# A change to a kernel

A Trainium2 kernel in raw Bass. Each change is traced through the code before it is run; then its result is given, and at the end why.

## The inputs

From the reference program:

~~~python
D_MODEL = 1024
BATCH = 1
SEQ = 1024
DEPTH = 1
PLE_DIM = 256
EXPAND = 2
D_MIX = EXPAND * D_MODEL
D_HGRN = D_MIX // 2
D_FOX = D_MIX - D_HGRN
HGRN_HEAD_DIM = 128
HGRN_HEADS = D_HGRN // HGRN_HEAD_DIM
FOX_HEAD_DIM = 64
FOX_HEADS = D_FOX // FOX_HEAD_DIM
HGRN_CHUNK = 32
FOX_BLOCK = 128
NORM_EPS = 1e-6
D_IN = 4 * D_HGRN + 4 * D_FOX + FOX_HEADS
SPLIT_POINTS = tuple(D_HGRN * j for j in range(1, 5)) + tuple(4 * D_HGRN + D_FOX * j for j in range(1, 5))
DEPTH_2 = 2
GRID_W = 64
CTX_LEN = 256
N_MIXERS = 2
HEAD_DIM = 64
N_HEADS = D_MODEL // HEAD_DIM
A_KV_HEADS = 4
A_GROUPS = N_HEADS // A_KV_HEADS
A_WINDOW = 128
A_BLOCK = 128
A_INNER = N_HEADS * HEAD_DIM
A_KV_DIM = A_KV_HEADS * HEAD_DIM
A_IN_DIM = 2 * A_INNER + 2 * A_KV_DIM
B_KH_MAX = 8
B_KW = 16
B_QW = 16
B_REG_W = 2 * B_KW
B_INNER = N_HEADS * HEAD_DIM
B_IN_DIM = 4 * B_INNER
ROPE_BASE = 10000.0
LN_EPS = 1e-5
NEG_INF = -1e30
DEEPNORM_ALPHA = (2.0 * DEPTH_2) ** 0.25
N_LAYERS_B = DEPTH_2 // 2
def setup_inputs(seed=0):
    out = dict(first_inputs(seed))
    for name, value in second_inputs(seed + 1).items():
        if name != "x":
            out[name + "_2"] = value
    return out
def setup_inputs(seed=0):
    import zlib
    import numpy as np
    out = dict(_drawn_inputs(seed))
    spreads = {}
    factors = {'b_ada_2': 8.0, 'a_sink_2': 45.56, 'b_rel_bias_2': 4.457, 'ctx_2': 2.828}
    for name, (base, spread) in spreads.items():
        noise = np.random.default_rng([zlib.crc32(name.encode()), seed]).standard_normal(out[name].shape)
        drawn = base * np.exp(spread * noise) if base else spread * noise
        out[name] = __import__('jax').numpy.asarray(drawn.astype(out[name].dtype))
    for name, factor in factors.items():
        out[name] = (out[name] * factor).astype(out[name].dtype)
    return out
~~~

## The kernel

This version passes the check below. Parts that the changes do not touch are left out, as marked.

~~~python
from contextlib import ExitStack
import numpy as np
import concourse.bass as bass
from concourse import mybir
F32 = mybir.dt.float32
F32R = mybir.dt.float32r
ALU = mybir.AluOpType
ACT = mybir.ActivationFunctionType
AX = mybir.AxisListType.X
ds = bass.ds
P = 128
T = 1024
D = 1024
C = 256
TC = T + C
KT = D // P
CH = 512
PLE = 256
HG = 8
PAIRS = 8
HD = 64
HGRN_CHUNK = 32
LEVELS = 7
# ... lines 24 to 29 left out
V_NORM, V_GN, V_FINAL, V_LNG, V_LNB, V_BADA, V_LB, V_END = 0, 8, 16, 24, 40, 56, 104, 112
K_ID, K_TRI, K_WIN, K_COL, K_ROW, K_END = 0, 128, 256, 256 + 640, 256 + 640 + 64, 256 + 640 + 64 + 10
U_HGRN = 0
U_FZ = U_HGRN + 4 * HG
# ... lines 34 to 43 left out
def build_program(nc, a):
    ctx = ExitStack()
    def sb(name, shape, dt=F32, at=None):
        return (at or ctx).enter_context(nc.sbuf_tensor(name, shape, dt))
    def sem(name):
        return ctx.enter_context(nc.semaphore(name))
    with ctx:
        ps = ctx.enter_context(nc.psum_tensor("ps", [P, 8 * CH], F32))
        def bank(b, n=1):
            return ps[:, b * CH:(b + n) * CH]
        h_dram = nc.dram_tensor("residual", [KT, P, TC], F32).ap()
        y_dram = nc.dram_tensor("y_parts", [2, 17, P, TC], F32).ap()
        consts = sb("consts", [P, K_END])
        vecs = sb("vecs", [P, V_END])
        ident = consts[:, K_ID:K_ID + P]
# ... lines 59 to 64 left out
        small = sb("small", [P, 8])
# ... lines 66 to 75 left out
        w_ready = sem("w_ready")
        w_used = sem("w_used")
# ... lines 78 to 83 left out
        u_hi = sb("u_hi", [P, KT, T], F32R, block1)
        u_lo = sb("u_lo", [P, KT, T], F32R, block1)
        u_ready = sem("u_ready")
        def token_means(pe, src, cols, b, k, n=KT):
# ... lines 88 to 109 left out
        def project(pe, n, slot, hi, lo, chunks, done, tiles=range(KT), first=0, start=True, stop=True, last=True,
                    ready=None, tiles_outer=False, late=None):
            pe.wait_ge(w_ready, n + 1)
            steps = [(c, i) for c in range(len(chunks)) for i in range(len(tiles))]
            if tiles_outer:
                steps.sort(key=lambda s: s[1])
            for c, i in steps:
                cols, out, waits = chunks[c]
                if i == 0:
                    for s, v in waits:
                        pe.wait_ge(s, v)
                if ready and (c == 0):
                    pe.wait_ge(*ready(i))
                if late and c == 1 and i == len(tiles) - 1:
                    pe.wait_ge(*late)
                for p, (w, u) in enumerate(((whi, hi), (whi, lo), (wlo, hi))):
                    mm = pe.matmul(out, w(slot, tiles[i]), u[:, first + i, cols],
                                   start=start and i == 0 and p == 0,
                                   stop=stop and i == len(tiles) - 1 and p == 2)
                if i == len(tiles) - 1:
                    mm.then_inc(w_used if last and c == len(chunks) - 1 else done, 1)
# ... lines 131 to 182 left out
        def norm1_dve(dve):
# ... lines 184 to 191 left out
            def low(k):
                dve.wait_ge(n1_hi, k + 1)
                dve.tensor_tensor(u_lo[:, k, :], x_sb[:, k, :], u_hi[:, k, :].bitcast(F32),
                                  ALU.subtract).then_inc(u_ready, 1)
            for k in range(KT):
                dve.scalar_tensor_tensor(x_sb[:, k, :], x_sb[:, k, :], vecs[:, V_NORM + k:V_NORM + k + 1],
                                         bank(6, 2), ALU.mult, ALU.mult).then_inc(n1_scaled, 1)
# ... lines 199 to 201 left out
        ph2 = ctx.enter_context(ExitStack())
        hgrn_masks = sb("hgrn_masks", [P, 2, T], at=ph2)
        z_f = sb("z_f", [P, T], at=ph2)
        t_a = sb("t_a", [P, T], at=ph2)
        t_g = sb("t_g", [P, T], at=ph2)
        k_t = sb("k_t", [P, T], at=ph2)
        q_t = sb("q_t", [P, T], at=ph2)
        i_t = sb("i_t", [P, T], at=ph2)
        b32 = sb("b32", [P, T], at=ph2)
        b128 = sb("b128", [P, T], at=ph2)
        off = sb("off", [P, 8, 4], at=ph2)
        tile_decay = sb("tile_decay", [P, 8], at=ph2)
        lev = sb("lev", [P, LEVELS, T], at=ph2)
        q_in = sb("q_in", [P, T], at=ph2)
        k_out = sb("k_out", [P, T], at=ph2)
# ... lines 217 to 229 stand in the diff
        ph2.close()
        h_chunk = sem("h_chunk")
        h_z = sem("h_z")
        h_t2 = sem("h_t2")
        h_k = sem("h_k")
        h_q = sem("h_q")
        h_it = sem("h_it")
        h_tr = sem("h_tr")
        h_tok = sem("h_tok")
        h_e = sem("h_e")
        h_x = sem("h_x")
        h_kout = sem("h_kout")
        h_ops = sem("h_ops")
        h_sg = sem("h_sg")
        h_lv = sem("h_lv")
        h_sc = sem("h_sc")
        h_acc = sem("h_acc")
        h_ds = sem("h_ds")
        h_s = sem("h_s")
        h_o = sem("h_o")
        h_sd = sem("h_sd")
# ... lines 251 to 385 stand in the diff
            dve.drain()
            dve.tensor_tensor(lnom[:], lnom[:], ssq[:], ALU.mult)
            dve.drain()
            dve.tensor_tensor(lnom[:], lnom[:], lnom[:], ALU.subtract)
# ... lines 390 to 491 stand in the diff
                self.NB, self.NA, self.NH = len(blocks), 2 * len(blocks), len(halves)
                self.silu = sb(f"{name}_silu", [P, q_cols], at=area)
                self.y = sb(f"{name}_y", [P, q_cols], at=area)
                self.q2 = [sb(f"{name}_q2_{i}", [P, q_cols], F32R, area) for i in range(2)]
# ... lines 496 to 516 left out
            def plan(self, ahead):
# ... lines 518 to 520 left out
                def add(group, eng, cost):
# ... lines 522 to 527 left out
                def value():
                    g = waiting.pop(0)
                    self.steps.append(("V", g))
                    _, u, _, c1 = self.groups[g]
# ... lines 532 to 707 left out
        class Flow:
# ... lines 709 to 794 left out
            def plan(self, before, turns, final, tables, last_fill):
# ... lines 796 to 798 left out
                FULL = 3 * KT
# ... lines 800 to 1078 left out
            def spill(self, act, it, cols):
                act.wait_ge(self.lo_done, self.y_parts(it, cols))
                done = self.spilled_early if cols in self.early else self.spilled
                for part, src in ((0, self.y_hi[:].bitcast(F32)), (1, self.y[:])):
                    act.dma_start(y_dram[part, self.y_index(it), :, cols], src[:, cols]).then_inc(done, 16)
# ... lines 1084 to 1088 left out
            def dve(self, dve, steps, start, masks, evacuate, load):
                for step in steps:
# ... lines 1091 to 1140 left out
                    elif step[0] == "O":
                        _, it, seg, seg_n = step
# ... lines 1143 to 1151 left out
                    elif step[0] == "Y":
                        _, it, cols = step
# ... lines 1154 to 1157 left out
                    elif step[0] == "D":
                        _, it, cols = step
                        y = self.y[:, cols]
                        dve.wait_ge(self.hi_done, self.y_parts(it, cols))
                        dve.tensor_tensor(y, y, self.y_hi[:, cols].bitcast(F32),
                                          ALU.subtract).then_inc(self.lo_done, 1)
# ... lines 1164 to 1180 left out
        fb = sb("fb", [16, 1], at=ph3)
        nf_b = sb("nf_b", [P, 2, T], at=ph3)
        nf_tri = sb("nf_tri", [P, 2, T], at=ph3)
        nf = nf_tri[:, 0, :]
        nf_t = nf_tri[:, 1, :]
# ... lines 1186 to 1191 left out
        nf_loaded = sem("nf_loaded")
        cond_set = sem("cond_set")
        cond_loaded = sem("cond_loaded")
        ada_loaded = [sem(f"ada_loaded{i}") for i in range(4)]
# ... lines 1196 to 1215 stand in the diff
            nc.scalar.activation(nf[r], nf[r], ACT.Ln, bias=1.0).then_inc(fz_act, 1)
        def fz_store(act):
            act.wait_ge(fz_done, 1)
# ... lines 1219 to 1225 stand in the diff
            r = slice(0, 16)
            dve.scalar_tensor_tensor(nf_t[r], nf_t[r], 0.0, nf[r], ALU.min, ALU.subtract)
            dve.drain()
            dve.tensor_tensor_scan(nf[r], nf_b[r, 0, :], nf_t[r], 0.0, ALU.mult, ALU.subtract)
            dve.drain().then_inc(fz_done, 1)
        def fox_units(it, kinds):
            return [(kind, it, U_FOX + 4 * it + "QKVG".index(kind), [(0, CH), (CH, CH)]) for kind in kinds]
        fox.plan(fox_units(0, "QK"),
                 [fox_units(it, "VG") + (fox_units(it + 1, "QK") if it + 1 < PAIRS else []) for it in range(PAIRS)],
# ... lines 1235 to 1241 stand in the diff
                fox.pe(pe, steps, flow, lambda s: [])
        def fox_act(act):
            def evacuate(act, ch):
                src, cols = fox.projected(ch), slice(ch["c0"], ch["c0"] + ch["n"])
                if ch["kind"] == "Q":
                    act.wait_ge(fox.scored, ch["scored"])
                    nc.scalar.activation(fox.q_hi[:, cols], src, ACT.Copy, scale=HD ** -0.5).then_inc(fox.high_out, 1)
                elif ch["kind"] == "K":
                    act.wait_ge(fox.scored, ch["scored"])
                    nc.scalar.copy(fox.k_hi[0][:, cols], src).then_inc(fox.high_out, 1)
                elif ch["kind"] == "V":
                    nc.scalar.copy(fox.vt[:, cols], src).then_inc(fox.act_out, 1)
                else:
                    nc.scalar.copy(fox.silu[:, cols], src).then_inc(fox.act_out, 1)
            def load(act, it, scores):
                if it == PAIRS:
                    return
                act.wait_ge(fox.shifted, scores)
# ... lines 1260 to 1269 left out
        def fox_dve(dve):
            def evacuate(dve, ch):
                src, cols = fox.projected(ch), slice(ch["c0"], ch["c0"] + ch["n"])
                if ch["kind"] == "Q":
                    dve.wait_ge(fox.high_out, ch["out"][1])
                    dve.scalar_tensor_tensor(fox.q_lo[:, cols], src, HD ** -0.5, fox.q_hi[:, cols].bitcast(F32),
                                             ALU.mult, ALU.subtract).then_inc(fox.dve_out, 1)
# ... lines 1277 to 1288 left out
            def masks(it, s, hd):
                w, l0 = s["blk"]["width"], s["blk"]["pieces"][s["piece"]]["l0"]
                full, end = min(w - P, l0 + CH), min(w, l0 + CH)
# ... lines 1292 to 1348 left out
        def two_chunks(b, waits):
            return [(slice(c * CH, c * CH + CH), bank(b + c), waits if c == 0 else []) for c in range(2)]
        def modulation(dve, l):
# ... lines 1352 to 1362 left out
            dve.tensor_scalar(mod_g[:, l], adv[:, 24 * l + 8:24 * l + 16, :], 1.0, None, ALU.add)
# ... lines 1364 to 1366 left out
            if l == 0:
                dve.tensor_copy(mod_shift[:, 0], adv[:, 0:8, :])
                dve.tensor_tensor(mod_g[:, 0, :, 0], mod_g[:, 0, :, 0], vecs[:, V_FINAL:V_FINAL + KT], ALU.mult)
            else:
                dve.tensor_tensor(mod_shift[:, 1], mod_g[:, 1], ln_b, ALU.mult)
                dve.drain()
                dve.tensor_tensor(mod_shift[:, 1], mod_shift[:, 1], adv[:, 24:32, :], ALU.add)
                dve.tensor_tensor(mod_g[:, 1], mod_g[:, 1], vecs[:, V_LNG:V_LNG + KT].unsqueeze(2)
                                  .broadcast_to([P, KT, 2]), ALU.mult)
# ... lines 1376 to 1382 stand in the diff
                                 ).then_inc(y4_loaded[0], 16)
        def out1_pe(pe):
            with pe.Fori(0, 2) as i:
                for r in range(2):
                    pe.wait_ge(y4_loaded[r], 16 * 16)
                    for m in range(4):
                        free = [(o_added, i * (m + 1))] + fox.free(2 * m) + fox.free(2 * m + 1)
                        project(pe, i * 8 + (U_OUT + 4 * r + m), m % 2, *y_parts[r],
                                two_chunks(2 * m, [] if r else free), o_chunk, start=r == 0, stop=r == 1)
        def out1_act(act):
            for s, v in fox.quiet():
                act.wait_ge(s, v)
            for i in range(2):
                act.dma_start(cond[:, i, :], a["cond"][i:i + 1, :].broadcast_to([P, D])).then_inc(cond_loaded, 16)
            def load_pair(p):
                if p >= 16:
                    act.wait_ge(w_used, U_OUT + 12)
# ... lines 1400 to 1406 left out
            nc.scalar.activation(cond.rearrange("p a t -> p (a t)"), cond.rearrange("p a t -> p (a t)"),
                                 ACT.Silu).then_inc(cond_set, 1)
# ... lines 1409 to 1428 left out
        def out1_dve(dve):
            dve.wait_ge(cond_set, 1)
            for what, n in OUT1_ORDER:
                if what == "pair":
                    dve.wait_ge(ada_loaded[n % 4], 16 * (n // 4 + 1))
                    for j in range(2):
                        w = ada_pair(n)[:, j, :]
                        for i, out in ((0, x_in[:, 1, :]), (1, w if n < 16 else x_in[:, 1, :])):
                            if i == 0 or n >= 16:
                                dve.drain()
                            ins = dve.tensor_tensor_reduce(out, w, cond[:, i, :], 1.0, small[:, 0:1], ALU.mult, ALU.add,
# ... lines 1440 to 1591 left out
                def ready(k):
                    return (self.y_first, 32 * (KT - 1) * (self.l + 1)) if k < KT - 1 else (
                        (self.y_early, 32 * len(mixer.early)) if self.by_parts else last)
# ... lines 1595 to 1699 left out
            def ready(self, k):
                return self.lo_set, self.base + k + 1
# ... lines 1702 to 1767 left out
                def unit(i, b, waits):
                    project(pe, j * 10 + (U_A + i), i % 2, mod_a.hi, mod_a.lo,
                            layer_a.span(b, waits, [mod_a.ctx_ready()]), wa.chunk, ready=mod_a.ready)
# ... lines 1771 to 1974 left out
        def store_b(act):
            for k in range(KT):
                act.wait_ge(layer_b.normed, KT + k + 1)
                nc.scalar.activation(layer_b.h[:, k, :], layer_b.h[:, k, :], ACT.Identity,
                                     bias=vecs[:, V_LNB + KT + k:V_LNB + KT + k + 1])
# ... lines 1980 to 1984 left out
        def _(sp):
            for i in range(4):
                sp.dma_start(x_sb[:, 2 * i:2 * i + 2, :], a["x_t"][:, 2 * i:2 * i + 2, :]).then_inc(x_loaded[i], 16)
            stream_loads(sp)
            sp.dma_start(vecs[:], a["vecs"]).then_inc(loaded, 16)
            sp.dma_start(consts[:], a["consts"]).then_inc(loaded, 16)
# ... lines 1991 to 1998 left out
        def _(pool):
            stream_splits(pool)
        @block.scalar
        def _(act):
# ... lines 2003 to 2018 left out
            nb_act(act)
            layer_b.act(act, nb)
            store_b(act)
        @block.tensor
# ... lines 2023 to 2029 stand in the diff
            gate_pe(pe)
            norm4_pe(pe)
            wa_pe(pe)
            layer_a.pe(pe, wa)
# ... lines 2034 to 2036 left out
        def _(dve):
# ... lines 2038 to 2059 left out
    cols = w[:, c0:c0 + width]
    if cols.shape[1] < width:
        cols = np.concatenate([cols, np.zeros((w.shape[0], width - cols.shape[1]), w.dtype)], 1)
# ... lines 2063 to 2091 left out
    for lv in range(LEVELS):
        H = 1 << lv
# ... lines 2094 to 2117 left out
    for part in range(4):
# ... lines 2119 to 2123 left out
    vecs = np.concatenate([_tiles(norm_w[0]), _tiles(hgrn_gn[0]), _tiles(final_norm_w),
                           _tiles(ln_g_2.reshape(-1)), _tiles(ln_b_2.reshape(-1)), _tiles(b_ada_2.reshape(-1)),
                           _tiles(hgrn_lb_logits[0])], 1)
# ... lines 2127 to 2153 left out
~~~

## The check

Each version is built for the chip and then run in the instruction-level simulator with its race detector on. The run must end, and the outputs must be finite and agree with the reference within bounds. A version can fail by a data race, a semaphore race, a deadlock, NaN or inf, wrong values, a read of memory that it has not written, or a refusal by the build. The simulator fills memory that was never written with NaN and refuses most reads of bytes that still belong to an earlier tile. The race detector takes semaphore waits and drains, with what follows from them, as order. Queue order serves between TensorE's matmuls and transposes, except in the row-tile case below; on another engine it does not order a compute instruction's write after an earlier compute instruction's read, whatever the distance. It also counts as data races, when nothing orders them, two engines on one PSUM bank and 32-partition quadrant, reads included; two matmuls from different row tiles of one tiling mode into one bank and quadrant; and two Pool instructions in which different Q7 cores both read or both write the same 16 partitions, the cores being counted from each operand's start partition. A wait on an engine's compute instruction covers its earlier compute instructions. Most reads of SBUF or PSUM bytes last written under another tensor's name are refused, padding included.

## Change 1, to the kernel above

~~~diff
--- before.py
+++ after.py
@@ -217,13 +217,12 @@
         k_tok = sb("k_tok", [P, 8, P], at=ph2)
         i_tok = sb("i_tok", [P, 8, P], at=ph2)
         scores = sb("scores", [P, 8, P], at=ph2)
-        pairs = z_f[:].rearrange("p (s t) -> p s t", s=2)
-        states = b32[:].rearrange("p (j t) -> p j t", t=P)
+        pairs = sb("pairs", [P, 2, CH], at=ph2)
+        states = sb("states", [P, 8, P], at=ph2)
         silu_h = sb("silu_h", [P, T], at=ph2)
         o_n = sb("o_n", [P, T], at=ph2)
         ssq = sb("ssq", [P, 8], at=ph2)
         rs8 = sb("rs8", [P, 8], at=ph2)
-        head_vec = sb("head_vec", [P, 4], at=ph2)
         lnom = sb("lnom", [P, 8], at=ph2)
         yh_hi = sb("yh_hi", [P, T], F32R, ph2)
         yh_lo = sb("yh_lo", [P, T], F32R, ph2)
@@ -251,135 +250,212 @@
         h_on = sem("h_on")
         h_yt = sem("h_yt")
         h_y = sem("h_y")
-        h_start = sem("h_start")
+        h_evac = sem("h_evac")
         h_hi = sem("h_hi")
         h_lo = sem("h_lo")
         h_spill = sem("h_spill")
         lb_set = sem("lb_set")
         lb_exp = sem("lb_exp")
+        def projections_of(pe, chunks, chunk_done, evacuated, hi, lo, ready):
+            for ch in chunks:
+                if ch["c"] == 0:
+                    pe.wait_ge(w_ready, ch["unit"] + 1)
+                if ch["seq"] >= 2:
+                    pe.wait_ge(evacuated, ch["seq"] - 1)
+                b, slot = ch["seq"] % 2 * CH, ch["unit"] % 2
+                for k in range(KT):
+                    if ch["seq"] == 0:
+                        pe.wait_ge(*ready(k))
+                    for p, (w, u) in enumerate(((whi, hi), (whi, lo), (wlo, hi))):
+                        mm = pe.matmul(ps[:, b:b + CH], w(slot, k), u[:, k, ch["c"] * CH:(ch["c"] + 1) * CH],
+                                       start=k == 0 and p == 0, stop=k == KT - 1 and p == 2)
+                        if k == KT - 1 and p == 2:
+                            mm.then_inc(w_used if ch["c"] else chunk_done, 1)
+                        yield mm
+        H_CHUNKS = [{"kind": kind, "head": h, "c": c, "unit": U_HGRN + 4 * h + j}
+                    for h in range(HG) for j, kind in enumerate("FQIG") for c in range(2)]
+        H_CHUNKS += [{"kind": "Z", "head": HG, "c": c, "unit": U_FZ} for c in range(2)]
+        for seq, ch in enumerate(H_CHUNKS):
+            ch["seq"] = seq
+        def hgrn_steps():
+            filled = 0
+            def fill(n):
+                nonlocal filled
+                out = []
+                n = min(n, 24 * len(H_CHUNKS) - filled)
+                while n:
+                    part = min(n, 24 - filled % 24)
+                    out.append(("F", part))
+                    filled += part
+                    n -= part
+                    if filled % 24 == 0:
+                        ch = H_CHUNKS[filled // 24 - 1]
+                        if ch["kind"] != "Z":
+                            out.append(("E", ch))
+                        if ch["kind"] == "F" and ch["c"]:
+                            out.append(("ZA", ch["head"]))
+                return out
+            def prepare(n, f):
+                out = []
+                for lv in range(LEVELS):
+                    out += [("EX", n, lv)] + fill(f[0])
+                out += [("EK", n)] + fill(f[1]) + [("MO", n)] + fill(f[1])
+                for lv in range(LEVELS):
+                    out += [("M", n, lv)] + fill(f[2])
+                return out
+            turns = [fill(48) + [("Z1", 0, 0)] + fill(8) + [("Z1", 0, 1), ("Z1", 0, 2), ("K", 0)] + fill(16)
+                     + [("Z1", 0, 3), ("Z1", 0, 4)] + fill(24) + prepare(0, (4, 4, 8)) + fill(192 - filled)]
+            for h in range(HG):
+                n, end = h + 1, 24 * len(H_CHUNKS) if h == HG - 1 else 192 * (h + 2)
+                s = [("IT", h)] + fill(8) + [("OWN", h)] + fill(8) + [("KT", h)] + fill(8)
+                s += [("LV", h, 0)] + fill(5) + [("LV", h, 1), ("DS", h)] + fill(5)
+                s += [("LV", h, 2)] + fill(7) + [("LV", h, 3)] + fill(7) + [("LV", h, 4)]
+                s += ([("Z1", n, 0)] if n < HG else []) + fill(6) + [("LV", h, 5)]
+                s += ([("Z1", n, 1)] if n < HG else []) + fill(6) + [("LV", h, 6)]
+                s += ([("Z1", n, 2), ("K", n)] if n < HG else []) + fill(6) + [("O", h)]
+                s += ([("Z1", n, 3), ("Z1", n, 4)] if n < HG else []) + fill(12) + [("ON", h)] + fill(14)
+                s += [("OUT", h)] + fill(8) + [("YH", h)]
+                s += prepare(n, (4, 4, 4)) if n < HG else []
+                s += [("SP", h)] + fill(end - filled)
+                turns.append(s)
+            return turns
+        H_TURNS = hgrn_steps()
         def hgrn_pe(pe):
-            def turn_outputs(h):
-                pe.wait_ge(h_start, 1)
-                pe.wait_ge(h_on, h)
-                for j in range(8):
-                    mm = pe.transpose(ps[:, 6 * CH + j * P:6 * CH + (j + 1) * P], o_n[:, j * P:(j + 1) * P], ident)
-                mm.then_inc(h_y, 1)
-            with pe.Fori(0, HG) as h:
-                n = h * 4 + U_HGRN
-                def unit(j, b, waits):
-                    project(pe, n + j, j % 2, u_hi, u_lo,
-                            [(slice(c * CH, c * CH + CH), bank(b + c), waits if c == 0 else []) for c in range(2)],
-                            h_chunk, ready=(lambda k: (u_ready, k + 1)) if j == 0 else None)
-                unit(0, 0, [(h_sc, h * 8)])
-                turn_outputs(h)
-                unit(1, 2, [])
-                unit(2, 4, [(h_on, h)])
-                unit(3, 0, [(h_z, h + 1)])
-                pe.wait_ge(h_it, h + 1)
-                pe.wait_ge(h_yt, h + 1)
-                for j in range(8):
-                    mm = pe.transpose(ps[:, 6 * CH + j * P:6 * CH + (j + 1) * P], i_t[:, j * P:(j + 1) * P], ident)
-                mm.then_inc(h_tr, 1)
-                for what in (h_k, h_q, h_sg):
-                    pe.wait_ge(what, h + 1)
-                for j in range(8):
-                    mm = pe.matmul(ps[:, j * P:(j + 1) * P], k_t[:, j * P:(j + 1) * P], q_t[:, j * P:(j + 1) * P],
-                                   start=True, stop=True)
-                mm.then_inc(h_lv, 1)
-                pe.wait_ge(h_kout, h + 1)
-                pe.wait_ge(h_tok, h * 2 + 1)
-                for j in range(8):
-                    mm = pe.transpose(ps[:, 6 * CH + j * P:6 * CH + (j + 1) * P], k_out[:, j * P:(j + 1) * P], ident)
-                mm.then_inc(h_tr, 1)
-                pe.wait_ge(h_ops, h + 1)
-                for lv in range(LEVELS):
-                    pe.wait_ge(h_sc, h * 8 + max(lv - 2, 0 if lv < 2 else 1))
-                    H = 1 << lv
-                    for j in range(8):
-                        q = lev[:, lv, j * P:(j + 1) * P].rearrange("p (g r t) -> p g r t", r=2, t=H)[:, :, 1, :]
-                        mm = pe.matmul(ps[:, (lv + 2) % 4 * CH + j * HD:(lv + 2) % 4 * CH + (j + 1) * HD],
-                                       lev[:, lv, j * P:(j + 1) * P], q, start=True, stop=True)
+            flow = projections_of(pe, H_CHUNKS, h_chunk, h_evac, u_hi, u_lo, lambda k: (u_ready, k + 1))
+            def tiles(b):
+                return [ps[:, b * CH + j * P:b * CH + (j + 1) * P] for j in range(8)]
+            def columns(t):
+                return [t[:, j * P:(j + 1) * P] for j in range(8)]
+            for step in [s for turn in H_TURNS for s in turn]:
+                what, h = step[0], step[1]
+                if what == "F":
+                    for _ in range(step[1]):
+                        next(flow)
+                elif what == "IT":
+                    pe.wait_ge(h_it, h + 1)
+                    pe.wait_ge(h_yt, h)
+                    for o, t in zip(tiles(6), columns(i_t)):
+                        mm = pe.transpose(o, t, ident)
+                    mm.then_inc(h_tr, 1)
+                elif what == "OWN":
+                    for done in (h_k, h_q):
+                        pe.wait_ge(done, h + 1)
+                    for o, k, q in zip(tiles(2), columns(k_t), columns(q_t)):
+                        mm = pe.matmul(o, k, q, start=True, stop=True)
                     mm.then_inc(h_lv, 1)
-                    if lv == 1:
-                        pe.wait_ge(h_tok, h * 2 + 2)
-                        for j in range(7):
-                            mm = pe.matmul(ps[:, 6 * CH + j * P:6 * CH + (j + 1) * P], k_tok[:, j, :], i_tok[:, j, :],
-                                           start=True, stop=True)
-                        mm.then_inc(h_ds, 1)
-                pe.wait_ge(h_acc, h + 1)
-                for j in range(8):
-                    o = ps[:, 4 * CH + j * P:4 * CH + (j + 1) * P]
-                    mm = pe.matmul(o, scores[:, j, :], i_tok[:, j, :], start=True, stop=j == 0)
-                    if j:
-                        pe.wait_ge(h_s, h * 7 + j)
-                        mm = pe.matmul(o, q_in[:, j * P:(j + 1) * P], states[:, j - 1, :], start=False, stop=True)
-                    mm.then_inc(h_o, 1)
-            turn_outputs(HG)
+                elif what == "KT":
+                    pe.wait_ge(h_kout, h + 1)
+                    pe.wait_ge(h_tok, h * 2 + 1)
+                    for o, t in zip(tiles(6), columns(k_out)):
+                        mm = pe.transpose(o, t, ident)
+                    mm.then_inc(h_tr, 1)
+                elif what == "LV":
+                    lv = step[2]
+                    pe.wait_ge(h_ops, h * LEVELS + lv + 1)
+                    if lv < 2:
+                        pe.wait_ge(h_on, h)
+                    else:
+                        pe.wait_ge(h_sc, h * 8 + max(lv - 3, 1))
+                    H, b = 1 << lv, 2 + (lv + 2) % 4
+                    for j, t in enumerate(columns(lev[:, lv, :])):
+                        q = t.rearrange("p (g r t) -> p g r t", r=2, t=H)[:, :, 1, :]
+                        mm = pe.matmul(ps[:, b * CH + j * HD:b * CH + (j + 1) * HD], t, q, start=True, stop=True)
+                    mm.then_inc(h_lv, 1)
+                elif what == "DS":
+                    pe.wait_ge(h_tok, h * 2 + 2)
+                    for j in range(7):
+                        mm = pe.matmul(tiles(6)[j], k_tok[:, j, :], i_tok[:, j, :], start=True, stop=True)
+                    mm.then_inc(h_ds, 1)
+                elif what == "O":
+                    pe.wait_ge(h_acc, h + 1)
+                    for j, o in enumerate(tiles(4)):
+                        mm = pe.matmul(o, scores[:, j, :], i_tok[:, j, :], start=True, stop=j == 0)
+                        if j:
+                            pe.wait_ge(h_s, h * 7 + j)
+                            mm = pe.matmul(o, columns(q_in)[j], states[:, j - 1, :], start=False, stop=True)
+                        mm.then_inc(h_o, 1)
+                elif what == "OUT":
+                    pe.wait_ge(h_on, h + 1)
+                    for o, t in zip(tiles(6), columns(o_n)):
+                        mm = pe.transpose(o, t, ident)
+                    mm.then_inc(h_y, 1)
+            pe.wait_ge(w_ready, U_FZ + 2)
+            pe.drain().then_inc(w_used, 1)
         def hgrn_act(act):
             act.wait_ge(lb_set, 1)
             act.dma_start(hgrn_masks[:], a["hgrn_masks"]).then_inc(loaded, 16)
             nc.scalar.activation(lnom[:], lnom[:], ACT.Exp).then_inc(lb_exp, 1)
             act.wait_ge(lb_set, 2)
             nc.scalar.activation(lnom[:], lnom[:], ACT.Ln, bias=1.0, scale=-1.0).then_inc(lb_exp, 1)
-            def high_part(h):
-                act.wait_ge(h_yt, h + 1)
-                act.wait_ge(h_spill, h * 32)
-                nc.scalar.copy(yh_hi[:], o_n[:]).then_inc(h_hi, 1)
-            def spill(h):
-                act.wait_ge(h_lo, h + 1)
-                for part, src in ((0, yh_hi), (1, yh_lo)):
-                    row = y_dram[part, h, :, 0:T] if isinstance(h, int) else (
-                        y_dram[part, ds(h, 1), :, 0:T].rearrange("a p t -> (a p) t"))
-                    act.dma_start(row, src[:].bitcast(F32)).then_inc(h_spill, 16)
-            with act.Fori(0, HG) as h:
-                act.wait_ge(h_chunk, h * 4 + 1)
-                act.wait_ge(w_used, h * 4 + 1)
-                nc.scalar.copy(z_f[:], bank(0, 2))
-                nc.scalar.activation(t_a[:], bank(0, 2), ACT.Abs)
-                act.drain()
-                nc.scalar.activation(t_a[:], t_a[:], ACT.Exp, scale=-1.0)
-                act.drain()
-                nc.scalar.activation(t_a[:], t_a[:], ACT.Ln, bias=1.0).then_inc(h_z, 1)
-                high_part(h)
-                act.wait_ge(h_t2, h + 1)
-                nc.scalar.activation(k_t[:], t_a[:], ACT.Exp).then_inc(h_k, 1)
-                for lv in range(LEVELS):
-                    act.wait_ge(h_e, h * 9 + (lv + 1))
+            for step in [s for turn in H_TURNS for s in turn]:
+                what, h = step[0], step[1]
+                if what == "E":
+                    ch = step[1]
+                    n, c = ch["head"], ch["c"]
+                    src, cols = bank(ch["seq"] % 2), slice(c * CH, (c + 1) * CH)
+                    act.wait_ge(w_used if c else h_chunk, ch["unit"] + 1)
+                    if ch["kind"] == "F":
+                        act.wait_ge(h_t2, n)
+                        nc.scalar.copy(z_f[:, cols], src)
+                        nc.scalar.activation(t_a[:, cols], src, ACT.Abs).then_inc(h_evac, 1)
+                    elif ch["kind"] == "Q":
+                        act.wait_ge(h_sc, 8 * n)
+                        ins = nc.scalar.activation(q_t[:, cols], src, ACT.Copy, scale=float(P) ** -0.5)
+                        ins.then_inc(h_evac, 1)
+                        if c:
+                            act.drain().then_inc(h_q, 1)
+                    elif ch["kind"] == "I":
+                        act.wait_ge(h_tr, 2 * n)
+                        nc.scalar.copy(i_t[:, cols], src).then_inc(h_evac, 1)
+                        if c:
+                            act.drain().then_inc(h_it, 1)
+                    else:
+                        act.wait_ge(h_yt, n)
+                        nc.scalar.activation(silu_h[:, cols], src, ACT.Silu).then_inc(h_evac, 1)
+                        if c:
+                            act.drain().then_inc(h_sg, 1)
+                elif what == "ZA":
+                    act.drain()
+                    nc.scalar.activation(t_a[:], t_a[:], ACT.Exp, scale=-1.0)
+                    act.drain()
+                    nc.scalar.activation(t_a[:], t_a[:], ACT.Ln, bias=1.0).then_inc(h_z, 1)
+                elif what == "K":
+                    act.wait_ge(h_t2, h + 1)
+                    act.wait_ge(h_sc, 8 * h)
+                    nc.scalar.activation(k_t[:], t_a[:], ACT.Exp).then_inc(h_k, 1)
+                elif what == "EX":
+                    lv = step[2]
+                    act.wait_ge(h_e, h * 8 + lv + 1)
                     nc.scalar.activation(lev[:, lv, :], lev[:, lv, :], ACT.Exp).then_inc(h_x, 1)
-                act.wait_ge(h_e, h * 9 + 9)
-                nc.scalar.activation(q_in[:], b128[:], ACT.Exp).then_inc(h_x, 1)
-                nc.scalar.activation(k_out[:], k_out[:], ACT.Exp)
-                nc.scalar.activation(tile_decay[:], b128[:].rearrange("p (j t) -> p j t", j=8)[:, :, P - 1],
-                                     ACT.Exp).then_inc(h_x, 1)
-                act.wait_ge(h_chunk, h * 4 + 2)
-                act.wait_ge(w_used, h * 4 + 2)
-                nc.scalar.activation(q_t[:], bank(2, 2), ACT.Copy, scale=float(P) ** -0.5).then_inc(h_q, 1)
-                spill(h)
-                act.wait_ge(h_chunk, h * 4 + 3)
-                act.wait_ge(w_used, h * 4 + 3)
-                nc.scalar.copy(i_t[:], bank(4, 2)).then_inc(h_it, 1)
-                act.wait_ge(h_chunk, h * 4 + 4)
-                act.wait_ge(w_used, h * 4 + 4)
-                nc.scalar.activation(silu_h[:], bank(0, 2), ACT.Silu).then_inc(h_sg, 1)
-                act.wait_ge(h_tr, h * 2 + 1)
-                nc.scalar.copy(i_tok[:].rearrange("p j t -> p (j t)"), bank(6, 2)).then_inc(h_tok, 1)
-                act.wait_ge(h_tr, h * 2 + 2)
-                nc.scalar.copy(k_tok[:].rearrange("p j t -> p (j t)"), bank(6, 2)).then_inc(h_tok, 1)
-                for j in range(8):
-                    if j % 4 == 0:
-                        act.wait_ge(h_o, h * 8 + (j + 4))
-                    nc.scalar.activation(q_in[:, j * P:(j + 1) * P], ps[:, 4 * CH + j * P:4 * CH + (j + 1) * P],
-                                         ACT.Square, accum_out=ssq[:, j:j + 1])
-                act.drain()
-                nc.scalar.activation(ssq[:], ssq[:], ACT.Sqrt, bias=small[:, 1:2], scale=1.0 / P).then_inc(h_sd, 1)
-            high_part(HG)
-            spill(HG)
+                elif what == "EK":
+                    act.wait_ge(h_e, h * 8 + 8)
+                    nc.scalar.activation(q_in[:], b128[:], ACT.Exp)
+                    nc.scalar.activation(k_out[:], k_out[:], ACT.Exp)
+                    nc.scalar.activation(tile_decay[:], b128[:].rearrange("p (j t) -> p j t", j=8)[:, :, P - 1],
+                                         ACT.Exp).then_inc(h_x, 1)
+                elif what in ("IT", "KT"):
+                    act.wait_ge(h_tr, h * 2 + (1 if what == "IT" else 2))
+                    nc.scalar.copy((i_tok if what == "IT" else k_tok)[:].rearrange("p j t -> p (j t)"), bank(6, 2)
+                                   ).then_inc(h_tok, 1)
+                elif what == "O":
+                    for j in range(8):
+                        if j % 4 == 0:
+                            act.wait_ge(h_o, h * 8 + (j + 4))
+                        nc.scalar.activation(q_in[:, j * P:(j + 1) * P], ps[:, 4 * CH + j * P:4 * CH + (j + 1) * P],
+                                             ACT.Square, accum_out=ssq[:, j:j + 1])
+                    act.drain()
+                    nc.scalar.activation(ssq[:], ssq[:], ACT.Sqrt, bias=small[:, 1:2], scale=1.0 / P).then_inc(h_sd, 1)
+                elif what == "YH":
+                    act.wait_ge(h_yt, h + 1)
+                    act.wait_ge(h_spill, h * 32)
+                    nc.scalar.copy(yh_hi[:], o_n[:]).then_inc(h_hi, 1)
+                elif what == "SP":
+                    act.wait_ge(h_lo, h + 1)
+                    for part, src in ((0, yh_hi), (1, yh_lo)):
+                        act.dma_start(y_dram[part, 1 + h, :, 0:T], src[:].bitcast(F32)).then_inc(h_spill, 16)
         def hgrn_dve(dve):
             lb_in = vecs[:, V_LB:V_LB + 8]
             dve.wait_ge(u_ready, KT)
-            for what in (o_n, silu_h, head_vec):
-                dve.memset(what[:], 0.0)
-            dve.drain().then_inc(h_start, 1)
             dve.tensor_tensor(lnom[:], lb_in, lb_in, ALU.subtract).then_inc(lb_set, 1)
             dve.wait_ge(lb_exp, 1)
             dve.reciprocal(ssq[:], lnom[:])
@@ -390,102 +466,110 @@
             dve.drain().then_inc(lb_set, 1)
             dve.wait_ge(lb_exp, 2)
             dve.wait_ge(loaded, 48)
-            def gate_outputs(h):
-                dve.wait_ge(h_y, h + 1)
-                dve.scalar_tensor_tensor(o_n[:], bank(6, 2), head_vec[:, 0:1], silu_h[:],
-                                         ALU.mult, ALU.mult).then_inc(h_yt, 1)
-            def low_part(h):
-                dve.wait_ge(h_hi, h + 1)
-                dve.tensor_tensor(yh_lo[:], o_n[:], yh_hi[:].bitcast(F32), ALU.subtract).then_inc(h_lo, 1)
-            with dve.Fori(0, HG) as h:
-                gate_outputs(h)
-                dve.drain()
-                dve.tensor_copy(head_vec[:, 0:1], vecs[:, ds(h + V_GN, 1)])
-                dve.tensor_copy(head_vec[:, 1:2], lnom[:, ds(h, 1)])
-                dve.drain()
-                dve.wait_ge(h_z, h + 1)
-                dve.scalar_tensor_tensor(t_g[:], z_f[:], 0.0, t_a[:], ALU.min, ALU.subtract)
-                dve.drain()
-                dve.tensor_tensor(t_a[:], t_g[:], z_f[:], ALU.subtract)
-                dve.tensor_scalar(t_g[:], t_g[:], head_vec[:, 1:2], None, ALU.add)
-                dve.drain()
-                dve.tensor_scalar(t_a[:], t_a[:], head_vec[:, 1:2], None, ALU.add).then_inc(h_t2, 1)
-                dve.tensor_tensor_scan(b32[:], hgrn_masks[:, 1, :], t_g[:], 0.0, ALU.mult, ALU.add)
-                dve.drain()
-                tot = b32[:].rearrange("p (j c t) -> p j c t", c=4, t=32)[:, :, :, 31]
-                dve.memset(off[:, :, 0], 0.0)
-                dve.tensor_copy(off[:, :, 1], tot[:, :, 0])
-                dve.tensor_tensor(off[:, :, 2], tot[:, :, 0], tot[:, :, 1], ALU.add)
-                dve.drain()
-                dve.tensor_tensor(off[:, :, 3], off[:, :, 2], tot[:, :, 2], ALU.add)
-                dve.drain()
-                dve.tensor_tensor(b128[:].rearrange("p (c t) -> p c t", t=32),
-                                  b32[:].rearrange("p (c t) -> p c t", t=32),
-                                  off[:].rearrange("p j c -> p (j c)").unsqueeze(2).broadcast_to([P, 32, 32]), ALU.add)
-                dve.drain()
-                for lv in range(LEVELS):
+            def halves(t, H):
+                return t.rearrange("p (g r t) -> p g r t", r=2, t=H)
+            def add_level(h, lv):
+                at = halves(scores[:].rearrange("p j t -> p (j t)"), 1 << lv)[:, :, 1, :]
+                ins = dve.tensor_tensor(at, at, pairs[:, lv % 2, :].rearrange("p (g t) -> p g t", t=1 << lv), ALU.add)
+                if lv + 1 == LEVELS:
+                    ins.then_inc(h_acc, 1)
+                add = ps[:, 6 * CH + lv * P:6 * CH + (lv + 1) * P]
+                if lv == 0:
+                    dve.wait_ge(h_ds, h + 1)
+                    dve.tensor_copy(states[:, 0, :], add).then_inc(h_s, 1)
+                else:
+                    dve.scalar_tensor_tensor(states[:, lv, :], states[:, lv - 1, :], tile_decay[:, lv:lv + 1],
+                                             add, ALU.mult, ALU.add).then_inc(h_s, 1)
+            for step in [s for turn in H_TURNS for s in turn]:
+                what, h = step[0], step[1]
+                lb = lnom[:, h:h + 1] if what == "Z1" else None
+                if what == "Z1" and step[2] == 0:
+                    dve.wait_ge(h_z, h + 1)
+                    dve.scalar_tensor_tensor(t_g[:], z_f[:], 0.0, t_a[:], ALU.min, ALU.subtract)
+                    dve.drain()
+                elif what == "Z1" and step[2] == 1:
+                    dve.tensor_tensor(t_a[:], t_g[:], z_f[:], ALU.subtract)
+                    dve.tensor_scalar(t_g[:], t_g[:], lb, None, ALU.add)
+                    dve.drain()
+                elif what == "Z1" and step[2] == 2:
+                    dve.tensor_scalar(t_a[:], t_a[:], lb, None, ALU.add).then_inc(h_t2, 1)
+                elif what == "Z1" and step[2] == 3:
+                    dve.tensor_tensor_scan(b32[:], hgrn_masks[:, 1, :], t_g[:], 0.0, ALU.mult, ALU.add)
+                    dve.drain()
+                elif what == "Z1":
+                    tot = b32[:].rearrange("p (j c t) -> p j c t", c=4, t=32)[:, :, :, 31]
+                    dve.memset(off[:, :, 0], 0.0)
+                    dve.tensor_copy(off[:, :, 1], tot[:, :, 0])
+                    dve.tensor_tensor(off[:, :, 2], tot[:, :, 0], tot[:, :, 1], ALU.add)
+                    dve.drain()
+                    dve.tensor_tensor(off[:, :, 3], off[:, :, 2], tot[:, :, 2], ALU.add)
+                    dve.drain()
+                    dve.wait_ge(h_x, h * 8)
+                    dve.tensor_tensor(b128[:].rearrange("p (c t) -> p c t", t=32),
+                                      b32[:].rearrange("p (c t) -> p c t", t=32),
+                                      off[:].rearrange("p j c -> p (j c)").unsqueeze(2).broadcast_to([P, 32, 32]),
+                                      ALU.add)
+                    dve.drain()
+                elif what == "EX":
+                    lv = step[2]
                     H = 1 << lv
-                    b = (b32 if 2 * H <= HGRN_CHUNK else b128)[:].rearrange("p (g r t) -> p g r t", r=2, t=H)
-                    e = lev[:, lv, :].rearrange("p (g r t) -> p g r t", r=2, t=H)
+                    if lv == 0:
+                        dve.wait_ge(h_lv, 8 * h)
+                    b, e = halves((b32 if 2 * H <= HGRN_CHUNK else b128)[:], H), halves(lev[:, lv, :], H)
                     mid = b[:, :, 0, H - 1:H].broadcast_to([P, T // (2 * H), H])
                     dve.tensor_tensor(e[:, :, 0, :], mid, b[:, :, 0, :], ALU.subtract)
                     dve.tensor_tensor(e[:, :, 1, :], b[:, :, 1, :], mid, ALU.subtract).then_inc(h_e, 1)
-                bt = b128[:].rearrange("p (j t) -> p j t", t=P)
-                dve.tensor_tensor(k_out[:].rearrange("p (j t) -> p j t", t=P),
-                                  bt[:, :, P - 1:P].broadcast_to([P, 8, P]), bt, ALU.subtract).then_inc(h_e, 2)
-                low_part(h)
-                dve.wait_ge(h_k, h + 1)
-                for lv in range(LEVELS):
-                    H = 1 << lv
-                    e = lev[:, lv, :].rearrange("p (g r t) -> p g r t", r=2, t=H)
-                    k = k_t[:].rearrange("p (g r t) -> p g r t", r=2, t=H)
-                    dve.wait_ge(h_x, h * 9 + (lv + 1))
+                elif what == "EK":
+                    bt = b128[:].rearrange("p (j t) -> p j t", t=P)
+                    dve.tensor_tensor(k_out[:].rearrange("p (j t) -> p j t", t=P),
+                                      bt[:, :, P - 1:P].broadcast_to([P, 8, P]), bt, ALU.subtract).then_inc(h_e, 1)
+                elif what == "MO":
+                    dve.wait_ge(h_x, h * 8 + 8)
+                    dve.wait_ge(h_k, h + 1)
+                    dve.wait_ge(h_q, h + 1)
+                    dve.tensor_tensor(k_out[:], k_out[:], k_t[:], ALU.mult).then_inc(h_kout, 1)
+                    dve.tensor_tensor(q_in[:], q_in[:], q_t[:], ALU.mult)
+                elif what == "M":
+                    lv = step[2]
+                    e, k, q = (halves(t, 1 << lv) for t in (lev[:, lv, :], k_t[:], q_t[:]))
                     dve.tensor_tensor(e[:, :, 0, :], e[:, :, 0, :], k[:, :, 0, :], ALU.mult)
-                dve.wait_ge(h_x, h * 9 + 9)
-                dve.tensor_tensor(k_out[:], k_out[:], k_t[:], ALU.mult).then_inc(h_kout, 1)
-                dve.wait_ge(h_q, h + 1)
-                dve.tensor_tensor(q_in[:], q_in[:], q_t[:], ALU.mult)
-                for lv in range(LEVELS):
-                    H = 1 << lv
-                    e = lev[:, lv, :].rearrange("p (g r t) -> p g r t", r=2, t=H)
-                    q = q_t[:].rearrange("p (g r t) -> p g r t", r=2, t=H)
                     dve.tensor_tensor(e[:, :, 1, :], e[:, :, 1, :], q[:, :, 1, :], ALU.mult)
-                dve.drain().then_inc(h_ops, 1)
-                own = hgrn_masks[:, 0, LEVELS * HD:LEVELS * HD + P]
-                dve.wait_ge(h_lv, h * 8 + 1)
-                dve.tensor_tensor(scores[:], bank(0, 2).rearrange("p (j t) -> p j t", t=P),
-                                  own.unsqueeze(1).broadcast_to([P, 8, P]), ALU.mult).then_inc(h_sc, 1)
-                def mask_level(lv):
+                    dve.drain().then_inc(h_ops, 1)
+                elif what == "OWN":
+                    own = hgrn_masks[:, 0, LEVELS * HD:LEVELS * HD + P]
+                    dve.wait_ge(h_lv, h * 8 + 1)
+                    dve.tensor_tensor(scores[:], bank(2, 2).rearrange("p (j t) -> p j t", t=P),
+                                      own.unsqueeze(1).broadcast_to([P, 8, P]), ALU.mult).then_inc(h_sc, 1)
+                elif what == "LV":
+                    lv = step[2]
+                    if lv:
+                        dve.drain()
                     dve.wait_ge(h_lv, h * 8 + (lv + 2))
                     dve.tensor_tensor(pairs[:, lv % 2, :].rearrange("p (j t) -> p j t", t=HD),
-                                      bank((lv + 2) % 4).rearrange("p (j t) -> p j t", t=HD),
+                                      bank(2 + (lv + 2) % 4).rearrange("p (j t) -> p j t", t=HD),
                                       hgrn_masks[:, 0, lv * HD:(lv + 1) * HD].unsqueeze(1).broadcast_to([P, 8, HD]),
                                       ALU.mult).then_inc(h_sc, 1)
-                mask_level(0)
-                for lv in range(LEVELS):
+                    if lv:
+                        add_level(h, lv - 1)
+                    if lv + 1 == LEVELS:
+                        dve.drain()
+                        add_level(h, lv)
+                elif what == "ON":
+                    dve.wait_ge(h_sd, h + 1)
+                    dve.reciprocal(rs8[:], ssq[:])
                     dve.drain()
-                    if lv + 1 < LEVELS:
-                        mask_level(lv + 1)
-                    H = 1 << lv
-                    at = scores[:].rearrange("p j t -> p (j t)").rearrange("p (g r t) -> p g r t", r=2, t=H)[:, :, 1, :]
-                    ins = dve.tensor_tensor(at, at, pairs[:, lv % 2, :].rearrange("p (g t) -> p g t", t=H), ALU.add)
-                    if lv + 1 == LEVELS:
-                        ins.then_inc(h_acc, 1)
-                    add = ps[:, 6 * CH + lv * P:6 * CH + (lv + 1) * P]
-                    if lv == 0:
-                        dve.wait_ge(h_ds, h + 1)
-                        dve.tensor_copy(states[:, 0, :], add).then_inc(h_s, 1)
-                    else:
-                        dve.scalar_tensor_tensor(states[:, lv, :], states[:, lv - 1, :], tile_decay[:, lv:lv + 1],
-                                                 add, ALU.mult, ALU.add).then_inc(h_s, 1)
-                dve.wait_ge(h_sd, h + 1)
-                dve.reciprocal(rs8[:], ssq[:])
-                dve.drain()
-                dve.tensor_tensor(o_n[:].rearrange("p (j t) -> p j t", t=P),
-                                  bank(4, 2).rearrange("p (j t) -> p j t", t=P),
-                                  rs8[:].unsqueeze(2).broadcast_to([P, 8, P]), ALU.mult).then_inc(h_on, 1)
-            gate_outputs(HG)
-            low_part(HG)
+                    dve.wait_ge(h_hi, h)
+                    dve.tensor_tensor(o_n[:].rearrange("p (j t) -> p j t", t=P),
+                                      bank(4, 2).rearrange("p (j t) -> p j t", t=P),
+                                      rs8[:].unsqueeze(2).broadcast_to([P, 8, P]), ALU.mult).then_inc(h_on, 1)
+                elif what == "OUT":
+                    dve.wait_ge(h_y, h + 1)
+                    dve.wait_ge(h_sg, h + 1)
+                    dve.scalar_tensor_tensor(o_n[:], bank(6, 2), vecs[:, V_GN + h:V_GN + h + 1], silu_h[:],
+                                             ALU.mult, ALU.mult).then_inc(h_yt, 1)
+                elif what == "YH":
+                    dve.wait_ge(h_hi, h + 1)
+                    dve.tensor_tensor(yh_lo[:], o_n[:], yh_hi[:].bitcast(F32), ALU.subtract).then_inc(h_lo, 1)
         class Attention:
             def __init__(self, name, blocks, halves, width, keys, q_cols, area, ahead=2):
                 self.blocks, self.halves, self.name = blocks, halves, name
@@ -1196,20 +1280,15 @@
         ada_done = sem("ada_done")
         area3 = sem("area3")
         nf_dram = nc.dram_tensor("nf_rows", [16, T], F32).ap()
-        def fz_pe(pe):
-            pe.wait_ge(h_sc, 8 * HG)
-            project(pe, U_FZ, 0, u_hi, u_lo, [(slice(c * CH, c * CH + CH), bank(2 + c), []) for c in range(2)], h_chunk)
-            pe.wait_ge(w_ready, U_FZ + 2)
-            pe.drain().then_inc(w_used, 1)
         def fz_act_part(act):
-            act.wait_ge(h_spill, 32 * (HG + 1))
+            act.wait_ge(h_spill, 32 * HG)
             act.dma_start(fb[:], a["fox_fb"]).then_inc(fb_loaded, 16)
             act.wait_ge(h_chunk, 4 * HG + 1)
             act.wait_ge(w_used, U_FZ + 1)
             act.wait_ge(fb_loaded, 16)
             r = slice(0, 16)
-            nc.scalar.activation(nf_t[r], ps[r, 2 * CH:2 * CH + T], ACT.Identity, bias=fb[:, 0:1])
-            nc.scalar.activation(nf[r], ps[r, 2 * CH:2 * CH + T], ACT.Abs, bias=fb[:, 0:1])
+            nc.scalar.activation(nf_t[r], ps[r, 0:T], ACT.Identity, bias=fb[:, 0:1])
+            nc.scalar.activation(nf[r], ps[r, 0:T], ACT.Abs, bias=fb[:, 0:1])
             act.drain()
             nc.scalar.activation(nf[r], nf[r], ACT.Exp, scale=-1.0)
             act.drain()
@@ -1219,7 +1298,7 @@
             act.dma_start(nf_dram, nf[0:16]).then_inc(nf_stored, 16)
             act.wait_ge(nf_stored, 16)
         def fz_dve(dve):
-            dve.wait_ge(h_spill, 32 * (HG + 1))
+            dve.wait_ge(h_spill, 32 * HG)
             dve.memset(nf_b[0:16, 0, :], 1.0)
             dve.drain().then_inc(area3, 1)
             dve.wait_ge(fz_act, 1)
@@ -1235,7 +1314,7 @@
                  {"Q": "dve", "K": "dve", "V": "act", "G": "act"}, 2, 2)
         def fox_pe(pe):
             def before(ch):
-                return [(h_yt, HG + 1)] if ch["seq"] == 0 else []
+                return [(h_yt, HG)] if ch["seq"] == 0 else []
             flow = fox.projections(pe, u_hi, u_lo, None, before)
             fox.pe(pe, fox.lead, flow, lambda s: [])
             for steps in fox.turns:
@@ -1376,7 +1455,7 @@
             dve.drain()
         def load_hgrn_parts(sp):
             sp.wait_ge(w_used, U_OUT)
-            sp.wait_ge(h_spill, 32 * (HG + 1))
+            sp.wait_ge(h_spill, 32 * HG)
             for k in range(KT):
                 for part in range(2):
                     sp.dma_start(y_parts[0][part][:, k, :].bitcast(F32), y_dram[part, 1 + k, :, 0:T]
@@ -2023,7 +2102,6 @@
         def _(pe):
             norm1_pe(pe)
             hgrn_pe(pe)
-            fz_pe(pe)
             fox_pe(pe)
             out1_pe(pe)
             ple_pe(pe)
~~~

### Trace

1. Hunks in order.
 - SBUF: `pairs` and `states` stop being views of `z_f` and `b32` and become own tensors (4 KiB each per partition). `head_vec` goes.
 - Semaphores: `h_start` becomes `h_evac`.
 - PE: `Fori` is replaced by an unrolled list `H_TURNS`. Projections alternate banks 0 and 1; own scores use banks 2-3; levels use `2 + (lv + 2) % 4`; outputs use 4-5; transposes and state sums use 6-7.
 - ACT and DVE walk the same list. `h_e`, `h_x` count 8 per head and `h_ops` 7 per head.
 - `fz_pe` goes; the Z unit joins the projections. `fz_act_part` reads `ps[r, 0:T]`.
 - Spill thresholds become `32 * HG`, fox's wait `(h_yt, HG)`.

2. Space and names. Growth is 8 KiB less 16 bytes. The weight buffers are left out, so the total cannot be formed. `pairs` is written by "LV" before `add_level` reads it. `states[:, 0, :]` is written before `states[:, 1, :]` uses it.

3. Fill counts. Turn 0 fills 48 + 8 + 16 + 24, then 28 + 4 + 4 + 56 = 188, then 4 more: 192. A middle turn reaches 24 after "KT", 29, 34, 41, 48 after "LV" 3, 54, 60, 66, 78, 92, 100, 128, 132, 136, 164, then 192. In turn 7 only 48 Z matmuls remain, and `min(n, ...)` stops there.

4. Can the projection banks be overwritten early? Chunk seq 2 reuses bank 0 and waits `h_evac` 1, which is chunk 0's evacuation. Chunk 64 waits 63, chunk 65 waits 64. The F evacuation increments on the second of its two reads, which covers the first. Closed by `pe.wait_ge(evacuated, ch["seq"] - 1)`.

5. Can the shared list deadlock? Q's evacuation for head n waits `h_sc` 8n, which needs "LV" 6 of head n-1. In turn n-1, Q chunk 0 ends at fill 72, past "LV" 6 at 60. F waits `h_t2` n, met in an earlier turn. "Z1" 0 waits `h_z`, whose "ZA" falls at fill 48, just before. "MO" waits `h_q` after Q chunk 1 at 96. Every wait points back in the list.

6. SBUF reuse. `k_t` and `q_t`: `h_sc` 8n follows DVE's products and PE's own scores of the preceding head. `lev`: DVE waits `h_lv` 8h before refilling. `b128`: `h_x` 8h covers ACT's reads. `o_n`: `h_hi` h covers ACT's copy. `t_a` on ACT alone: K's read and the next F write have ACT drains between them, such as the one with `h_q`. `pairs`: within a head, `if lv: dve.drain()` stands between the add that reads a half and the product that rewrites it.

7. PSUM levels. The bank list is lv 0: 4, 1: 5, 2: 2, 3: 3, 4: 4, 5: 5, 6: 2. For lv 0 and 1, `h_on` h covers the earlier ON read of banks 4-5. For lv 2 and 3, `h_sc` 8h + 1 covers OWN's read of banks 2-3.
 Does lv 4 wait for the reader of lv 0? On DVE, OWN brings `h_sc` to 8h + 1, LV 0 to 8h + 2, LV 1 to 8h + 3, LV 2 to 8h + 4. PE waits `h_sc, h * 8 + max(lv - 3, 1)`:
 - lv 4: waits 8h + 1, needs 8h + 2 (bank 4).
 - lv 5: waits 8h + 2, needs 8h + 3 (bank 5).
 - lv 6: waits 8h + 3, needs 8h + 4 (bank 2).
 All three are one short. The old formula used `lv - 2`, giving 2, 3 and 4 with the same rotation of four banks.

8. Does another PE wait between LV 0 and LV 4 supply the order? For h = 0: LV 1 waits `h_ops` 2 and `h_on` 0; `h_ops` comes from "M" steps before LV 0 on DVE. DS waits `h_tok` 2, from ACT's copy of bank 6, which follows PE's own transposes. LV 2 and LV 3 wait `h_sc` 1. The fills there run F chunk 1 of the next head, whose start waits for ACT evacuating an earlier chunk; that evacuation waits nothing from DVE's LV 0. `w_ready` is not waited, as that chunk has c = 1. LV 4 itself waits `h_ops` 5 and `h_sc` 1. Nothing reaches DVE's read `bank(2 + (lv + 2) % 4)` at lv 0, while PE writes `ps[:, b * CH + j * HD ...]` in bank 4. The fills between only make time, and time is not an order.
 The Trainium skill, on the PSUM page, says a TensorE write and a VectorE read in one bank and quadrant need a semaphore and the hardware does not arbitrate. This is a data race by missing order, at h = 0 already.

9. Remaining PSUM. OUT writes bank 6 after `h_on`, which follows the state reads; IT waits `h_yt` h; O waits `h_acc`, after LV 4 and 5 are read. These close. FZ in banks 0-1: where fox projects is left out; its first wait on `h_yt` concerns banks 6-7, but the deciding lines are not printed.

10. Tail. Rows 1 to 8 of `y_dram` are written with `1 + h` and loaded with `1 + k`. `h_spill` ends at 256 = 32 * 8. `h_chunk` and `w_used` reach 33 at Z, and the drain brings `w_used` to 34, with `w_ready` waited as before. These agree.

11. Ranking. The missing order of LV 4 against LV 0's mask read, repeated at LV 5 and LV 6, exists on every schedule, since no chain of waits covers it. A build refusal for space is possible but cannot be shown. The forecast is a data race on PSUM bank 4 in the first head, reported by the detector even if the values come out right.

Verdict before the run: it fails with a data race (chance of passing: 5 in 100).

### Result

The version failed with a data race.

~~~text
PsumBankConflict: PSUM bank conflict (core 0): PE WRITE(ps) and the earlier DVE READ(ps) both use PSUM bank 4, partitions 0-31, and nothing orders them: the earlier instruction is DVE instruction #69 and engine PE is only synchronized with DVE instructions through #68.
Prior Instruction I-21804 : DVE TensorTensor wait:S[h_lv]>=2 out=[dt.float32@pairs_set:[[1024, 128], [1, 512]]] in=[dt.float32@ps_set+2048:[[4096, 128], [1, 512]], dt.float32@hgrn_masks_set:[[2048, 128], [0, 8], [1, 64]]] op=AluOpType.mult  update:S[h_sc]++1
Current Instruction I-4933 :  PE Matmult wait:S[h_sc]>=1 out=[dt.float32@ps_set+2048:[[4096, 128], [1, 64]]] in=[dt.float32@lev_set+4112:[[7168, 128], [32, 4], [1, 16]], dt.float32@lev_set+4096:[[7168, 128], [1, 128]]] start_tensor_calc=True stop_tensor_calc=True tile_size=(128, 128) tile_position=(0, 0) 
~~~

## Trying a fix

Step 7 found this fault. `ps_set+2048` is bank 4; the DVE read with `h_lv` >= 2 is LV 0 of head 0, and the PE write from `lev_set+4096` with `h_sc` >= 1 is LV 4. The threshold needs one more at LV 4, 5 and 6.

~~~diff
--- before.py
+++ after.py
@@ -356,5 +356,5 @@
                         pe.wait_ge(h_on, h)
                     else:
-                        pe.wait_ge(h_sc, h * 8 + max(lv - 3, 1))
+                        pe.wait_ge(h_sc, h * 8 + max(lv - 2, 1))
                     H, b = 1 << lv, 2 + (lv + 2) % 4
                     for j, t in enumerate(columns(lev[:, lv, :])):
~~~

With `lv - 2` the waits for lv 2 to 6 become 8h plus 1, 1, 2, 3 and 4, so each level follows the mask read that last used its bank. The DVE steps that raise these counts come earlier in the shared list, so no cycle arises, and no count or space changes. The remaining risk is fox's first projection against `fz_act_part` reading banks 0-1: fox's bank choice is left out, though its `h_yt` wait makes banks 6-7 likely. Chance of passing: 91 in 100.

The patched version passed the check.

The run bears out that LV 4, 5 and 6 now wait for the last reader of their bank, and the check found no second fault behind this one; the patched version was not run on a chip. The patch cures the fault and gives up only the overlap that was unsafe. The forecast's "makes banks 6-7 likely" rests on left-out lines, and the pass does not prove which banks fox uses.

## Why change 1 failed

The deciding rule is in the check and in the Trainium skill's PSUM page: a TensorE write and a VectorE access to one bank and quadrant need an order from semaphore waits, direct or through a chain of them. Before the change, `max(lv - 2, 0 if lv < 2 else 1)` supplied that order. A collision raises `PSUM_COLLISION`, and the colliding read mostly returns wrong data. The failing version is therefore unsafe on a chip, though the fills between the levels may hide it (not run).

The trace in hindsight. Steps 7 and 8 decided it, and both hold: a comparison of each count waited with the count needed, then a search for any other order. One sentence of step 5 is false: "Every wait points back in the list". In `("LV", h, 1)` DVE runs `add_level(h, 0)`, which waits for `h_ds`, and PE raises that in `("DS", h)`, the next step of the list. That wait points one step forward. It still closes, because PE's "LV" 1 and "DS" wait only for `h_ops`, `h_on` and ACT's `h_tok`, none of which needs DVE to have passed that wait.

Step 2's space total and step 9's fox banks rested on left-out lines. The pass of the patched version settles both for the check: the program builds, and fox's projections raise no conflict. It also bears out the conclusion of step 5 that the list does not deadlock.

To carry over. When a kernel is restructured around a rotation of PSUM banks, recompute for each reuse the semaphore value at which the bank's last reader has finished, and compare it with the wait; an offset one too low leaves the bank unguarded unless another chain of waits supplies the order, and other work in between does not supply it.
